# A change to a kernel

A Trainium2 kernel in raw Bass. Each change is traced through the code before it is run; then its result is given, and at the end why.

## The inputs

From the reference program:

~~~python
D_MODEL = 1024
BATCH = 1
SEQ = 256
DEPTH = 2
DEC_BATCH = 8
DEC_SEQ = 1
PAST_LEN = 1024
PAGE_SIZE = 128
N_POOL_LAYERS = (DEPTH + 1) // 2
N_NSA_LAYERS = DEPTH // 2
POOL_WINDOWS = (2, 4, 8, 16)
N_POOL_GROUPS = len(POOL_WINDOWS)
POOL_GROUP = D_MODEL // N_POOL_GROUPS
POOL_BUF = max(POOL_WINDOWS) - 1
N_HEADS = 16
HEAD_DIM = D_MODEL // N_HEADS
N_KV_HEADS = 4
GQA = N_HEADS // N_KV_HEADS
CMP_BLOCK = 32
SLC_BLOCK = 64
SLC_TOPK = 16
WINDOW = 512
Q_BLOCK = 64
N_BRANCH = 3
KV_W = N_KV_HEADS * HEAD_DIM
Q_W = N_HEADS * HEAD_DIM
NSA_IN_COLS = Q_W + 6 * KV_W + N_BRANCH * N_HEADS
FORCE_BONUS = 1000.0
D_FF = 3584
N_EXPERTS = 8
TOP_K = 2
EPS = 1e-6
NEG = -1e30
kernel_name = 'pool_nsa_hybrid_decode_step'
_drawn_inputs = setup_inputs
def setup_inputs(seed: int = 0) -> dict:
    key = jax.random.key(seed)
    k = jax.random.split(key, 24)
    f32 = jnp.float32
    n_pages = PAST_LEN // PAGE_SIZE
    n_used = DEC_BATCH * n_pages
    n_phys = n_used + n_used // 4
    win_buf = min(WINDOW, PAST_LEN)
    def nrm(kk, shape, s):
        return jax.random.normal(kk, shape, f32) * s
    page_table = jax.random.permutation(k[5], n_phys)[:n_used].astype(jnp.int32).reshape(DEC_BATCH, n_pages)
    return {
        'x_prompt': nrm(k[0], (BATCH, SEQ, D_MODEL), 1.0),
        'x_sample': nrm(k[1], (DEC_BATCH, DEC_SEQ, D_MODEL), 1.0),
        'state_pool': nrm(k[2], (N_POOL_LAYERS, DEC_BATCH, POOL_BUF, D_MODEL), 1.0),
        'cache_kv': nrm(k[3], (N_NSA_LAYERS, n_phys, PAGE_SIZE, 4, N_KV_HEADS, HEAD_DIM), 1.0),
        'state_win': nrm(k[4], (N_NSA_LAYERS, DEC_BATCH, win_buf, 2, N_KV_HEADS, HEAD_DIM), 1.0),
        'page_table': page_table,
        'norm_mix': 1.0 + nrm(k[6], (DEPTH, D_MODEL), 0.05),
        'w_pool': nrm(k[7], (N_POOL_LAYERS, N_POOL_GROUPS, POOL_GROUP, POOL_GROUP), POOL_GROUP ** -0.5),
        'pool_scale': 0.5 + nrm(k[8], (N_POOL_LAYERS, D_MODEL), 0.05),
        'w_nsa_in': nrm(k[9], (N_NSA_LAYERS, D_MODEL, NSA_IN_COLS), D_MODEL ** -0.5),
        'w_cmp_k': (1.0 + nrm(k[10], (N_NSA_LAYERS, CMP_BLOCK, N_KV_HEADS), 0.1)) / CMP_BLOCK,
        'w_cmp_v': (1.0 + nrm(k[11], (N_NSA_LAYERS, CMP_BLOCK, N_KV_HEADS), 0.1)) / CMP_BLOCK,
        'w_nsa_out': nrm(k[12], (N_NSA_LAYERS, Q_W, D_MODEL), Q_W ** -0.5),
        'norm_ffn': 1.0 + nrm(k[13], (DEPTH, D_MODEL), 0.05),
        'w_ffn_gate': nrm(k[14], (N_POOL_LAYERS, D_MODEL, D_FF), D_MODEL ** -0.5),
        'w_ffn_up': nrm(k[15], (N_POOL_LAYERS, D_MODEL, D_FF), D_MODEL ** -0.5),
        'w_ffn_down': nrm(k[16], (N_POOL_LAYERS, D_FF, D_MODEL), D_FF ** -0.5),
        'w_router': nrm(k[17], (N_NSA_LAYERS, D_MODEL, N_EXPERTS), D_MODEL ** -0.5),
        'w_moe_gate': nrm(k[18], (N_NSA_LAYERS, N_EXPERTS, D_MODEL, D_FF), D_MODEL ** -0.5),
        'w_moe_up': nrm(k[19], (N_NSA_LAYERS, N_EXPERTS, D_MODEL, D_FF), D_MODEL ** -0.5),
        'w_moe_down': nrm(k[20], (N_NSA_LAYERS, N_EXPERTS, D_FF, D_MODEL), D_FF ** -0.5),
        'norm_final': 1.0 + nrm(k[21], (D_MODEL,), 0.05),
    }
def setup_inputs(seed=0):
    import zlib
    import numpy as np
    out = dict(_drawn_inputs(seed))
    spreads = {}
    factors = {'w_cmp_k': 8.0, 'w_cmp_v': 6.163}
    for name, (base, spread) in spreads.items():
        noise = np.random.default_rng([zlib.crc32(name.encode()), seed]).standard_normal(out[name].shape)
        drawn = base * np.exp(spread * noise) if base else spread * noise
        out[name] = __import__('jax').numpy.asarray(drawn.astype(out[name].dtype))
    for name, factor in factors.items():
        out[name] = (out[name] * factor).astype(out[name].dtype)
    return out
~~~

## The kernel

This version passes the check below. Parts that the changes do not touch are left out, as marked.

~~~python
from contextlib import ExitStack
import numpy as np
import concourse.bass as bass
from concourse import mybir
F32 = mybir.dt.float32
I32 = mybir.dt.int32
U32 = mybir.dt.uint32
ALU = mybir.AluOpType
ACT = mybir.ActivationFunctionType
AX = mybir.AxisListType.X
P = 128
D = 1024
# ... lines 13 to 15 left out
T = TP + TS
# ... lines 17 to 35 left out
NE = 8
# ... lines 37 to 41 left out
TT = T // 3
CT = 32
# ... lines 44 to 46 left out
CAP = NT * CT
# ... lines 48 to 51 left out
NTC = 3
# ... lines 53 to 55 left out
LOOP0 = NE - 1
# ... lines 57 to 64 left out
def constants():
# ... lines 66 to 68 left out
    out["ident"] = np.eye(P)
# ... lines 70 to 94 left out
    out["before"] = p[:, None] < np.arange(TT)[None, :]
# ... lines 96 to 101 left out
    out["token"] = p[:, None] + TT * np.arange(NTC)[None, :]
# ... lines 103 to 111 left out
    before = np.zeros((P, TS))
# ... lines 113 to 120 left out
class Steps:
    def __init__(self, eng, sem):
        self.eng, self.sem, self.n, self.per, self.it = eng, sem, 0, 0, None
    def __call__(self, ins):
        ins.then_inc(self.sem, 1)
        self.n += 1
    def settle(self):
        if self.it is None:
            self.eng.wait_ge(self.sem, self.n)
        else:
            self.eng.wait_ge(self.sem, self.it * self.per + self.n)
# ... lines 132 to 140 left out
def build(nc, x_prompt, x_sample, state_pool, cache_kv, state_win, page_table, norm_mix, w_pool, pool_scale,
# ... lines 142 to 146 left out
    with ctx:
        def sb(name, shape, dt=F32):
            return ctx.enter_context(nc.sbuf_tensor(name, shape, dt))
        def sem(name):
            return ctx.enter_context(nc.semaphore(name))
        mm = nc.tensor.matmul
# ... lines 153 to 157 left out
        def K(name, rows=P):
            a, n = cols[name]
            return cst[0:rows, a:a + n]
        ident = K("ident")
        ones = K("ones")
# ... lines 163 to 179 left out
        banks = ctx.enter_context(nc.psum_tensor("banks", [P, 8, 512], F32))
# ... lines 181 to 246 left out
        (_, xn_f, xe_f, msg_f, mh_f, ynat, Pm_f, Gm_f, GT, lg_f, l2_f, eq_f, oh1_f, oh2_f, sel_f, gate_f,
# ... lines 248 to 254 left out
        Pm, Gm = (a.rearrange("p (j s) -> p j s", j=NTC) for a in (Pm_f, Gm_f))
# ... lines 256 to 265 left out
        rows_of = sb("rows_of", [P, 1], U32)
# ... lines 267 to 271 left out
        eps = sb("eps", [P, 1])
        consts_in, vecs_in, xin, xsin, states_in, wpool_in, band_in, small_in, wcmp_in = (
            sem(n) for n in ("consts_in", "vecs_in", "xin", "xsin", "states_in", "wpool_in", "band_in", "small_in",
                             "wcmp_in"))
        tile_in = [sem(f"tile_in{s}") for s in range(NK)]
        kv_in = [sem(f"kv_in{k}") for k in range(12)]
        stage_in = [sem(f"stage_in{i}") for i in range(3)]
        stored, rows_moved = sem("stored"), sem("rows_moved")
        g_in, rows_ready = sem("g_in"), sem("rows_ready")
        xt_ps, xt_act, xt_dve, tok_sums, tok_root, vec_ps, vec_sb, wkT_ps, wkT_sb, wb_ready = (
            sem(n) for n in ("xt_ps", "xt_act", "xt_dve", "tok_sums", "tok_root", "vec_ps", "vec_sb", "wkT_ps", "wkT_sb",
                             "wb_ready"))
        sq_ready, sq_added, ms_ready, rms_ready, h_ready = (sem(n) for n in (
            "sq_ready", "sq_added", "ms_ready", "rms_ready", "h_ready"))
        band_ready, pool_ps, pool_act, pool_dve, mixed, pool_added = (sem(n) for n in ("band_ready", "pool_ps", "pool_act", "pool_dve", "mixed", "pool_added"))
        gu_ps, silu_done, hid_done, down_ps, ffn_added = (sem(n) for n in (
            "gu_ps", "silu_done", "hid_done", "down_ps", "ffn_added"))
        proj_ps, gate_scaled, proj_dve, nat_ps, nat_act, nat_dve, gates_ps, gate_e, gates_ready = (sem(n) for n in (
            "proj_ps", "gate_scaled", "proj_dve", "nat_ps", "nat_act", "nat_dve", "gates_ps", "gate_e", "gates_ready"))
        qz_zero, qz_ready, cp_ready, vcp_ps, vcp_sb, rep_ps, vcz_ready, cs_ps, cs_in, cs_exp, cs_w = (
            sem(n) for n in ("qz_zero", "qz_ready", "cp_ready", "vcp_ps", "vcp_sb", "rep_ps", "vcz_ready", "cs_ps",
                             "cs_in", "cs_exp", "cs_w"))
        kt_ps, kt_act, kt_dve, sc_done, comp_ps, comp_read, picked_all, xc_ps, kc_act, kc_dve, kc_used = (sem(n) for n in (
            "kt_ps", "kt_act", "kt_dve", "sc_done", "comp_ps", "comp_read", "picked_all", "xc_ps", "kc_act", "kc_dve", "kc_used"))
        dec_max, dec_exp, imp_in, imp_ps, gd_ps, dec_sum, dec_scaled, cr_sb, vd_ps = (sem(n) for n in (
            "dec_max", "dec_exp", "imp_in", "imp_ps", "gd_ps", "dec_sum", "dec_scaled", "cr_sb", "vd_ps"))
        ps_ps, ps_in, ps_max, ps_exp, pw_ready, pt_ps, pt_sb, pv_done, o_sb = (sem(n) for n in (
            "ps_ps", "ps_in", "ps_max", "ps_exp", "pw_ready", "pt_ps", "pt_sb", "pv_done", "o_sb"))
        pdt_ps, pdt_sb, od_sb, wo_ps, wo_added = (sem(n) for n in ("pdt_ps", "pdt_sb", "od_sb", "wo_ps", "wo_added"))
        xn_ps, xn_act, xn_dve, lg_ps, top_gap, top_exp, sel_ready, pos_ps, table_ready = (sem(n) for n in (
            "xn_ps", "xn_act", "xn_dve", "lg_ps", "top_gap", "top_exp", "sel_ready", "pos_ps", "table_ready"))
        P_ready, G_ready, xe_ps, xe_sb, tile_used, mgu_ps, msilu, mhid, mt_sb = (sem(n) for n in (
            "P_ready", "G_ready", "xe_ps", "xe_sb", "tile_used", "mgu_ps", "msilu", "mhid", "mt_sb"))
        gt_ps, gt_sb, yn_sb, so_ps, so_added, yt_ps, y_ready, y_stored = (sem(n) for n in (
            "gt_ps", "gt_sb", "yn_sb", "so_ps", "so_added", "yt_ps", "y_ready",
# ... lines 307 to 313 stand in the diff
        Q_TILE0 = KV_TILE0 + 3
        O_TILE0 = Q_TILE0 + 2
        assert O_TILE0 + 2 == USES_BEFORE * NSLOT
        N_PROJ = 21
        ROUNDS = 12
        def slot_view(s, shape):
            if shape == "up":
                return ring[:, s, :].rearrange("p (c f) -> p c f", c=NC)
            return ring[:, s, :].rearrange("p (q n) -> p q n", q=FS)
        def extra(s):
            return 16 if s in (O_TILE0 % NSLOT, (O_TILE0 + 1) % NSLOT) else 0
        def wait_tile(eng, t):
            eng.wait_ge(tile_in[t % NSLOT], 16 * (t // NSLOT + 1) + (16 if t >= O_TILE0 else 0))
        def wait_expert_tile(eng, i, kind, k):
            old = 0 if k >= NSLOT else 16 * USES_BEFORE + extra(k)
            eng.wait_ge(tile_in[k], i * (16 * 3) + (old + 16 * (kind + 1)))
        def ffn_tile(wg, wu, wd, j):
            g, kind = divmod(j, 3)
            if kind < 2:
                w = (wg, wu)[kind]
                return w.rearrange("(c p) f -> p c f", p=P)[:, :, g * FG:(g + 1) * FG], "up"
            return wd.rearrange("(q p) n -> p q n", p=P)[:, g * FS:(g + 1) * FS, :], "down"
        ring_f = ring[:, :, :].rearrange("p s n -> p (s n)")
        def expert_view(kind, k):
            if kind != DOWN:
                return ring_f[:, 4 * HW * k:4 * HW * (k + 1)]
            part, q = divmod(k, 4)
            n = PART_R[part] * D
            at = part * 4 * PART_R[0] * D + q * n
            return ring_f[:, at:at + n]
        def used(i, kind, k):
            return i * EXPERT_TILES + (kind * NK + k + 1)
        def tiles_before(i):
            if isinstance(i, int):
                return sum(ITEM_TILES[:i])
            return i * LT + (sum(ITEM_TILES[:LOOP0]) - LOOP0 * LT)
        def part_tiles_before(i):
            if isinstance(i, int):
                return 2 * sum(n - 1 for n in ITEM_TILES[:i])
            return i * (2 * (LT - 1)) + 2 * (sum(n - 1 for n in ITEM_TILES[:LOOP0]) - LOOP0 * (LT - 1))
        def turned_before(i):
            if isinstance(i, int):
                return 2 * sum(ITEM_TILES[:i])
            return i * (2 * LT) + 2 * (sum(ITEM_TILES[:LOOP0]) - LOOP0 * LT)
# ... lines 358 to 372 left out
        def _(sp):
# ... lines 374 to 473 left out
            def expert_tile(i, kind, k, weights):
# ... lines 475 to 478 left out
                elif not isinstance(i, int) or i > 0:
# ... lines 480 to 499 left out
            def chosen(i):
                return sp.value_load(items[0:1, i:i + 1] if isinstance(i, int) else items[0:1, bass.ds(i, 1)],
                                     min_val=0, max_val=NR * NE - 1)
            sp.wait_ge(table_ready, 1)
            for i in range(1, LOOP0):
# ... lines 505 to 507 left out
            with sp.Fori(LOOP0, count) as i:
# ... lines 509 to 511 left out
            for j in range(NTC):
                sp.wait_ge(y_ready, j + 1)
                n = min(TT, TP - j * TT)
                sp.dma_start(y_prompt[0, j * TT:j * TT + n], yout[0:n, j, :]).then_inc(y_stored, 16)
            sp.dma_start(y_sample.rearrange("b q d -> (b q) d"), yout[n:TT, NTC - 1, :]).then_inc(y_stored, 16)
# ... lines 517 to 519 left out
        def _(gp):
# ... lines 521 to 564 left out
            gp.dma_start(h_rows.rearrange("(j p) d -> p j d", p=TT), xn[0:TT]).then_inc(stored, 16)
            def fetch_rows(i, nt):
                gp.wait_ge(rows_sb, i + 1)
                gp.wait_ge(xe_ps, i + 1)
                gp.indirect_dma_start(out=xg[0:CT * nt, :], out_offset=None, in_=h_rows,
                                      in_offset=bass.IndirectOffsetOnAxis(ap=rows_of[0:CT * nt, 0:1], axis=0)
                                      ).then_inc(xg_in, 16)
            gp.wait_ge(stored, 16 * 10)
            for i in range(LOOP0):
                fetch_rows(i, ITEM_TILES[i + 1])
            gp.wait_ge(xg_in, 16 * LOOP0)
            gp.dma_start(g_final[0:TT, :], bc(norm_final, 0, TT)).then_inc(xg_in, 16)
        @block.tensor
        def _(pe):
# ... lines 579 to 592 left out
            for c in range(NC):
                for j in range(2):
                    tr(banks[:, c, j * P:(j + 1) * P], x_nat[:, j, c * P:(c + 1) * P], ident)
                tr(banks[:, c, TP:T], samp[0:TS, c * P:(c + 1) * P], ident[0:TS, 0:TS]).then_inc(xt_ps, 1)
            pe.wait_ge(vecs_in, 6 * 16)
            pe.wait_ge(xt_dve, 1)
            tr(banks[:, 0, 0:48], vec_rows[:, :], ident[0:48, 0:48]).then_inc(vec_ps, 1)
# ... lines 600 to 675 left out
            for g in range(NG + 1):
# ... lines 677 to 680 left out
                if g == 0:
# ... lines 682 to 684 left out
                    for a in range(2):
                        last = mm(banks[:, 4, 64 * a:64 * (a + 1)], K("k_rows", NKV)[:, P * a:P * (a + 1)],
# ... lines 687 to 721 left out
            for a in range(2):
                last = tr(banks[0:NCMP_P, 7, P * a:P * (a + 1)], vcp[:, a, :], ident)
            last.then_inc(vcp_ps, 1)
            pe.wait_ge(proj_dve, 12)
            for w in range(9):
# ... lines 727 to 732 left out
                for c in range(4):
                    last = tr(banks[0:rows, 4 + w % 4, c * P:(c + 1) * P], zkv[:, 4 * quad + c, j * P:j * P + rows],
                              ident)
# ... lines 736 to 738 left out
            for j in range(3):
                rows = P if j < 2 else TS
                last = tr(banks[0:rows, 5, 48 * j:48 * (j + 1)], gz[0:48, j * P:j * P + rows], ident[0:48, 0:48])
            last.then_inc(gates_ps, 1)
            mm(banks[:, 2, 0:KVW], K("blk_of", NCMP_P), vcn_p[0:NCMP_P, :], start=True, stop=True).then_inc(rep_ps, 1)
            pe.wait_ge(picked_all, 2 * TS)
            for b in range(TS):
                last = tr(banks[:, b // 4, P * (b % 4):P * (b % 4 + 1)],
                          cmp_rows[:, 2 * b:2 * b + 2].rearrange("p m d -> p (m d)"), ident)
# ... lines 748 to 763 left out
            def prompt_compressed_rows():
                pe.wait_ge(cr_sb, 1)
                for n in range(4):
                    last = tr(banks[:, 1, P * n:P * (n + 1)], pc_turned[:, P * n:P * (n + 1)], ident)
# ... lines 768 to 778 left out
            def key_round(r):
# ... lines 780 to 782 left out
                for i in range(4):
                    if r:
                        pe.wait_ge(kt_dve if i % 2 else kt_act, 2 * (r - 1) + i // 2 + 1)
                    for c in range(4):
                        last = tr(banks[:, 4 + i, P * c:P * (c + 1)], kpart[p][:, i, c, P * a:P * (a + 1)], ident)
# ... lines 788 to 806 left out
            for r in range(ROUNDS):
# ... lines 808 to 815 left out
                if r == 3:
                    pe.wait_ge(gates_ready, 1)
                    pe.wait_ge(dec_max, 1)
                    mm(banks[:, 3, 64:112], K("spread_b", TS), gn[0:TS, 2, :], start=True, stop=True).then_inc(gd_ps, 1)
                if r == 5:
                    pe.wait_ge(imp_in, 1)
                    mm(banks[:, 3, 0:NSLC_D], K("same_kv"), sm16[:, 0:NSLC_D], start=True, stop=True).then_inc(imp_ps, 1)
            score_round(ROUNDS - 1)
            pe.wait_ge(cs_w, 1)
            for i in range(2):
                last = tr(banks[:, 7, P * i:P * (i + 1)], pcp_f[:, P * i:P * (i + 1)], ident)
# ... lines 827 to 842 left out
            def prompt_transposes(pair):
                m, a, g, i = where(pair)
                for k2 in range(2):
# ... lines 846 to 849 left out
                    for r in range(2):
                        for t in range(i + 1):
                            at = (r * (i + 1) + t) * P
                            last = tr(banks[:, 2 + k2, at:at + P], PR[:, n % 8, r, t * P:(t + 1) * P], ident)
# ... lines 854 to 872 left out
            def compressed_value_rows():
                for b in range(TS):
                    x, z = divmod(b, 2)
                    for a in range(2):
                        last = mm(banks[32 * x:32 * (x + 1), 6, KVW * z + P * a:KVW * z + P * (a + 1)],
                                  vcT[b // 4][:, b % 4, a], ident, start=True, stop=True, skip_group_check=True)
                last.then_inc(pdt_ps, 1)
            def compressed_weight_columns():
                pe.wait_ge(imp_in, 1)
                for x in range(4):
                    last = mm(banks[32 * x:32 * (x + 1), 3, 0:32], sc_c, ident[:, 32 * x:32 * (x + 1)],
                              start=True, stop=True, skip_group_check=True)
                last.then_inc(pdt_ps, 1)
            def selected_weight_columns():
                pe.wait_ge(dec_scaled, 1)
                for c in range(8):
                    last = tr(banks[:, c // 4, (c % 4) * P:(c % 4 + 1) * P], sc_s[:, c * P:(c + 1) * P], ident)
                    if c % 4 == 3:
                        last.then_inc(pdt_ps, 1)
            def window_weight_columns():
                pe.wait_ge(dec_scaled, 2)
                for c in range(4):
                    last = tr(banks[:, 7, c * P:(c + 1) * P], sc_w[:, c * P:(c + 1) * P], ident)
                last.then_inc(pdt_ps, 1)
            def own_weight_columns():
                pe.wait_ge(pdt_sb, 6)
                for r in range(2):
                    last = tr(banks[0:TS, 7, P * r:P * (r + 1)], pn[:, r, :], ident)
# ... lines 901 to 927 left out
            def decode_outputs():
                pe.wait_ge(od_nat, 1)
                for n in range(4):
                    last = tr(banks[:, 7, P * n:P * (n + 1)], odn[:, P * n:P * (n + 1)], ident)
# ... lines 932 to 956 left out
            def after_out(c):
# ... lines 958 to 960 left out
                for j in range(NTC):
                    last = mm(banks[0:TT, 7, NE * j:NE * (j + 1)], xw[:, c, j * TT:(j + 1) * TT], router[:, c, :],
# ... lines 963 to 972 left out
                for j in range(NTC):
                    last = tr(banks[0:TT, 1 + j, (c % 4) * P:(c % 4 + 1) * P], xw[:, c, j * TT:(j + 1) * TT], ident)
# ... lines 975 to 989 left out
            for j in range(NTC):
                last = tr(banks[0:TT, 0, j * P:(j + 1) * P], rms[:, j * TT:(j + 1) * TT], ident)
# ... lines 992 to 994 left out
            for j in range(NTC):
                for q in range(j + 1):
                    mm(banks[0:TT, 6, 32 + NE * j:32 + NE * (j + 1)],
                       K("before", TT) if q == j else ones[0:TT, 0:TT], sel[0:TT, q], start=(q == 0), stop=(q == j))
            for q in range(NTC):
                last = mm(banks[:, 6, 64:64 + NE], ones[0:TT, :], sel[0:TT, q], start=(q == 0), stop=(q == NTC - 1))
            last.then_inc(pos_ps, 1)
            def gather(nt):
                cap = CT * nt
                for c in range(NC):
                    if c == 4:
                        last.then_inc(xe_half, 1)
                    for j in range(NTC):
                        last = mm(banks[:, 4 + 3 * (c // 4), (c % 4) * cap:(c % 4 + 1) * cap],
                                  xn[0:TT, j, c * P:(c + 1) * P], Pm[0:TT, j, 0:cap], start=(j == 0), stop=(j == NTC - 1))
                last.then_inc(xe_ps, 1)
            def rows_of_next(i):
                pe.wait_ge(P_ready, i + 2)
                for j in range(NTC):
                    for t in range(LT):
                        for hf in range(2):
                            q = 2 * hf + t
                            last = mm(banks[CT * q:CT * (q + 1), 4, :], Pm[0:TT, j, CT * t:CT * (t + 1)],
                                      xn[0:TT, j, 512 * hf:512 * (hf + 1)], start=(j == 0), stop=(j == NTC - 1),
                                      skip_group_check=True)
                last.then_inc(xe_ps, 1)
            def turn_next(i):
                pe.wait_ge(rows_sb, i * 1 + 1)
                for b in range(4):
                    last = tr(banks[:, 5, P * b:P * (b + 1)], xg[:, P * b:P * (b + 1)], ident)
                last.then_inc(xe_ps, 1)
            def turn_rows(i, nt):
                cap = CT * nt
                pe.wait_ge(xg_in, i * 16 + 16)
                for c in range(NC):
                    last = tr(banks[:, 4 + c // 4, (c % 4) * cap:(c % 4 + 1) * cap],
                              xg[0:cap, c * P:(c + 1) * P], ident[0:cap, 0:cap])
                last.then_inc(xe_ps, 1)
            keep_clock(2, 4)
            pe.wait_ge(xn_act, 5)
            pe.wait_ge(xn_dve, 1)
            pe.wait_ge(P_ready, 1)
            gather(ITEM_TILES[0])
            mm(banks[:, 5, 0:P], ones, ident, start=True, stop=True).then_inc(so_ps, NC)
            def products(kind, c, t, w):
                for part in range(2):
                    for q in range(4):
                        cols = w[:, PART_AT[part]:PART_AT[part] + 4 * PART_W[part]]
                        last = mm(banks[CT * q:CT * (q + 1), 2 * t + part, 0:PART_W[part]], xe[:, c, CT * t:CT * (t + 1)],
                                  cols.rearrange("p (j s e) -> p s j e", j=4, s=4)[:, q], start=(c == 0), stop=(c == NC - 1),
                                  skip_group_check=True)
                return last
            def gate_stage(i, first, nt, before):
                if not first:
                    pe.wait_ge(mt_sb, turned_before(i))
                for c in range(NC):
                    if first and c % 4 == 0:
                        pe.wait_ge(xe_sb, c // 4 + 1)
                    if c == 0 and not first:
                        pe.wait_ge(xe_sb, i * 2 + 2)
                    wait_expert_tile(pe, i, GATE, c)
                    for t in range(nt):
                        last = products(GATE, c, t, expert_view(GATE, c))
                        if c == NC - 1 and t < nt - 1:
                            last.then_inc(mgu_ps, 1)
# ... lines 1060 to 1065 stand in the diff
                    for t in range(nt):
                        if c == 0:
                            pe.wait_ge(msilu, tiles_before(i) + (t + 1))
                        last = products(UP, c, t, expert_view(UP, c))
                        if c == NC - 1 and t < nt - 1:
                            last.then_inc(mgu_ps, 1)
                    last.then_inc(tile_used, 1)
# ... lines 1073 to 1090 stand in the diff
                for r in range(PART_R[part]):
                    for n in range(4 * places[0], 4 * places[1]):
                        place, q = divmod(n, 4)
                        t, h = (q % 2, 2 * (q // 2) + place) if place < 2 else (2, (q + 2) % 4)
                        at = PART_W[0] * part + CT * (PART_R[part] * q4 + r)
                        last = mm(banks[CT * q:CT * (q + 1), 6 + place // 2, 256 * (place % 2):256 * (place % 2 + 1)],
                                  mh[:, t, at:at + CT], w[:, r, 256 * h:256 * (h + 1)],
                                  start=(k == 0 and r == 0 and place != 1), stop=(k == NK - 1 and r == PART_R[1] - 1),
# ... lines 1099 to 1120 stand in the diff
                    if not isinstance(i, int) and 2 <= k < 6:
                        for w in ((0, 1), (2,), (3,), (4, 5))[k - 2]:
                            if w == 5:
                                pe.wait_ge(xe_sb, i * 2 + 4)
                            rows_of_x(w)
            def scatter(i, nt, c):
                if c == 0:
                    pe.wait_ge(gt_sb, i + 1 if isinstance(i, int) else i * 2 + (2 - LOOP0))
                    pe.wait_ge(yn_sb, i + 1 if isinstance(i, int) else i * 2 + (2 - LOOP0))
                if c >= 2:
                    pe.wait_ge(so_added, i * NC + (NC + c - 1))
                for q in range(4):
                    at = c * P + CT * q
                    last = mm(banks[CT * q:CT * (q + 1), 6 + c % 2, 0:T], ynat[0:CT * nt, at:at + CT], GT[0:CT * nt, :],
                              start=True, stop=True, skip_group_check=True)
                last.then_inc(so_ps, 1)
            def rows_of_x(w):
                j, hf = divmod(w, 2)
                for c in range(4):
                    mm(banks[0:TT, w, c * P:(c + 1) * P], xT[:, 4 * hf + c, j * TT:(j + 1) * TT], ident,
                       start=(c == 0), stop=(c == 3), skip_group_check=True)
            def item(i, first, nt, before, after):
                gate_stage(i, first, nt, before)
                up_stage(i, first, nt, after)
                down_stage(i, nt, after)
            for i in range(LOOP0):
                item(i, i == 0, ITEM_TILES[i], ITEM_TILES[i - 1], ITEM_TILES[i + 1])
            pe.wait_ge(table_ready, 1)
            count = pe.value_load(n_items[0:1, 0:1], min_val=NE, max_val=MAXI)
            with pe.Fori(LOOP0, count) as i:
                item(i, False, LT, NT, LT)
                keep_clock(1, 7)
                pe.wait_ge(gt_sb, i * 2 + (2 - LOOP0))
                pe.wait_ge(yn_sb, i * 2 + (1 - LOOP0))
            for j in range(NTC):
                mm(banks[0:TT, 2 * j, :], GT[0:64, j * TT:(j + 1) * TT], ynat[0:64, 0:512],
                   start=False, stop=True, skip_group_check=True).then_inc(yt_ps, 1)
                mm(banks[0:TT, 2 * j + 1, :], GT2[64:P, j * TT:(j + 1) * TT], ynat[64:P, 512:1024],
                   start=False, stop=True, skip_group_check=True).then_inc(yt_ps, 1)
        @block.scalar
        def _(act):
# ... lines 1162 to 1182 left out
            for c in range(5, NC):
                act.wait_ge(xt_ps, c + 1)
                nc.scalar.copy(xT[:, c], banks[:, c, 0:T]).then_inc(xt_act, 1)
# ... lines 1186 to 1200 left out
            for w in range(0, 9, 2):
# ... lines 1202 to 1204 left out
                nc.scalar.copy(dst, banks[0:(P if j < 2 else TS), 4 + w % 4, :]).then_inc(nat_act, 1)
# ... lines 1206 to 1209 left out
            for dst, x in ((kcT[0], 0), (vcT[0], 1)):
                for hf in range(2):
                    v = banks[HD * hf:HD * (hf + 1), 0, :].rearrange("p (b n s a k) -> p b a n s k", b=4, n=16, s=2, a=2)
                    for k2 in range(2):
                        nc.scalar.copy(dst[HD * k2:HD * (k2 + 1), :, :, 16 * hf:16 * (hf + 1)], v[:, :, :, :, x, k2]
                                       ).then_inc(kc_act, 1)
            for r in range(ROUNDS):
                for i in (0, 2):
# ... lines 1218 to 1220 left out
                    nc.scalar.copy(KT[:, r % 2, i], banks[:, 4 + i, :]).then_inc(kt_act, 1)
                if r == 0:
                    act.wait_ge(cs_ps, 1)
                    nc.scalar.copy(pc_turned, banks[:, 1, :]).then_inc(cr_sb, 1)
# ... lines 1225 to 1234 left out
            nc.scalar.copy(pcT, banks[:, 7, 0:TP]).then_inc(pdt_sb, 1)
            act.wait_ge(pdt_ps, 2)
            nc.scalar.copy(vcn, banks[:, 6, :].rearrange("p (z n) -> p z n", z=2)).then_inc(pdt_sb, 1)
            act.wait_ge(pdt_ps, 3)
            nc.scalar.copy(PcT, banks[:, 3, 0:32]).then_inc(pdt_sb, 1)
            for q in range(2):
                act.wait_ge(pdt_ps, q + 4)
                nc.scalar.copy(hT[:, 2 + 2 * q:4 + 2 * q, 0:2 * P], banks[:, q, :].rearrange("p (m n) -> p m n", m=2)
# ... lines 1243 to 1245 left out
            for p in range(18):
# ... lines 1247 to 1254 left out
                if p >= 2:
                    width = 2 * P * (p % 2 + 1)
                    for q in (2 * p - 4, 2 * p - 3):
# ... lines 1258 to 1260 left out
                        nc.scalar.copy(PT[q % 4][:, 0:width], banks[:, 2 + q % 2, 0:width]).then_inc(pt_sb, 1)
                if p == 3:
                    act.wait_ge(pdt_ps, 6)
                    nc.scalar.copy(PwT_f, banks[:, 7, :]).then_inc(pdt_sb, 1)
                if p == 5:
                    act.wait_ge(pdt_ps, 7)
                    nc.scalar.copy(PnT_f[0:TS, :], banks[0:TS, 7, 0:2 * P]).then_inc(pdt_sb, 1)
                if p == 14:
                    act.wait_ge(vd_ps, 13)
                    nc.scalar.copy(odn, banks[:, 6, :]).then_inc(od_nat, 1)
            def rows_out(hf, j):
                nc.scalar.copy(xn[0:TT, j, 512 * hf:512 * (hf + 1)], banks[0:TT, 1 + j, :]).then_inc(xn_act, 1)
            for c in range(NC):
                act.wait_ge(wo_added, c + 1)
                fn(sq[:, c], xT[:, c], ACT.Square).then_inc(sq_ready, 1)
                if c == 4:
                    act.wait_ge(xn_ps, 1)
                    for j in range(NTC):
                        rows_out(0, j)
            act.wait_ge(ms_ready, 3)
            fn(rms[:, :], banks[:, 0, 0:T], ACT.Sqrt, bias=eps[:, 0:1], scale=1.0 / D).then_inc(rms_ready, 1)
            act.wait_ge(xn_ps, 2)
            for j in range(2):
                rows_out(1, j)
            act.wait_ge(top_gap, 1)
            fn(one[0:TT, 6:9], one[0:TT, 6:9], ACT.Exp).then_inc(top_exp, 1)
            def xe_copies(nt, first=False):
                cap = CT * nt
                for hf in range(2):
                    if first:
                        act.wait_ge(xe_ps if hf else xe_half, 1)
                    nc.scalar.copy(xe[:, 4 * hf:4 * hf + 4, 0:cap],
                                   banks[:, 4 + (3 if first else 1) * hf, 0:4 * cap].rearrange("p (c s) -> p c s", c=4)).then_inc(xe_sb, 1)
            xe_copies(ITEM_TILES[0], True)
            def item(i, nt, after):
                for t in range(nt):
                    if t < nt - 1:
                        act.wait_ge(mgu_ps, part_tiles_before(i) + (t + 1))
                    else:
                        act.wait_ge(tile_used, used(i, GATE, NK - 1))
                    for part in range(2):
                        a = PART_W[0] * part
                        last = fn(msg[:, t, a:a + PART_W[part]], banks[:, 2 * t + part, 0:PART_W[part]], ACT.Silu)
                    last.then_inc(msilu, 1)
# ... lines 1305 to 1313 stand in the diff
                if isinstance(i, int):
                    act.wait_ge(xe_ps, i + 2)
                    xe_copies(after)
                else:
                    act.wait_ge(xe_ps, i * 2 + (LOOP0 + 3 - 2 * LOOP0))
                    turned = banks[:, 5, :].rearrange("p (c h s) -> p c h s", c=4, h=2)
                    for hf in range(2):
                        nc.scalar.copy(xe[:, 4 * hf:4 * hf + 4, 0:CT * LT], turned[:, :, hf]).then_inc(xe_sb, 1)
                act.wait_ge(tile_used, i * EXPERT_TILES + EXPERT_TILES)
                for hf in range(2):
                    if hf and not isinstance(i, int):
                        act.wait_ge(gt_sb, i * 2 + (2 - LOOP0))
                    last = nc.scalar.copy(ynat[0:64, 512 * hf:512 * (hf + 1)], banks[64 * hf:64 * (hf + 1), 6, :])
                    if hf == 0 and not isinstance(i, int):
                        last.then_inc(yn_sb, 1)
                if nt == 3:
                    for h in range(4):
                        q = (h + 2) % 4
                        last = nc.scalar.copy(ynat[64:96, 256 * h:256 * (h + 1)], banks[CT * q:CT * (q + 1), 7, 0:256])
                last.then_inc(yn_sb, 1)
            for i in range(LOOP0):
                item(i, ITEM_TILES[i], ITEM_TILES[i + 1])
            act.wait_ge(table_ready, 1)
            count = act.value_load(n_items[0:1, 0:1], min_val=NE, max_val=MAXI)
            with act.Fori(LOOP0, count) as i:
                item(i, LT, LT)
            for j in range(NTC):
                act.wait_ge(yt_ps, 2 * j + 2)
                fn(y_sq[0:TT], banks[0:TT, Y_PAIRS[j]:Y_PAIRS[j] + 2, :], ACT.Square, accum_out=y_ss[0:TT, j:j + 1]
                   ).then_inc(sq_ready, 1)
                act.wait_ge(sq_ready, 3 * NC + j + 1)
                fn(y_rms[0:TT, j:j + 1], y_ss[0:TT, j:j + 1], ACT.Sqrt, bias=eps[0:TT, 0:1], scale=1.0 / D
                   ).then_inc(rms_ready, 1)
        @block.vector
        def _(dve):
# ... lines 1349 to 1413 left out
            def pick_own(m):
# ... lines 1415 to 1417 left out
                tt(picked.rearrange("p (x d) -> p x d", x=8), banks[:, 7, :].rearrange("p (x d) -> p x d", x=8),
                   bc(K("own_sk"), 2, HD), ALU.mult).then_inc(comp_read, 1)
                dve.wait_ge(comp_read, m + 1)
                red(cmp_rows[:, m], picked.rearrange("p (x d) -> p d x", x=8), AX, ALU.add).then_inc(picked_all, 1)
            for g in range(NG + 1):
                if g == 1:
                    dve.wait_ge(wkT_ps, 1)
                    V.tensor_copy(wkT[:, :, :, :].rearrange("p a s c -> p (a s c)"), banks[:, 4, 0:128]).then_inc(wkT_sb, 1)
                    tt(wb[:, :, :], bc(wn[:, :, :].rearrange("p s k -> p (s k)"), 1, 4), bc(K("quarter"), 2, 8), ALU.mult
# ... lines 1427 to 1513 left out
            def compressed_softmax():
                dve.wait_ge(cs_ps, 2)
                for i in range(2):
                    for a in range(2):
                        pcv, cbv = (v.rearrange("p (i a k g n) -> p i a k g n", i=2, a=2, k=2, g=GQA)[:, i, a]
                                    for v in (pcp_f, K("cmp_bias")))
# ... lines 1520 to 1525 left out
            def repeat_values():
                dve.wait_ge(rep_ps, 1)
                for a in range(2):
                    src = bc(banks[:, 2, P * a:P * (a + 1)].rearrange("p (k d) -> p k d", k=2), 1, GQA)
                    mask = bc(K("head_of")[:, 8 * a:8 * (a + 1)].rearrange("p (g k) -> p g k", g=GQA), 3, HD)
                    tt(vcz[:, 4 * a:4 * (a + 1)].rearrange("p g (k d) -> p g k d", k=2), src, mask, ALU.mult
                       ).then_inc(vcz_ready, 1)
            def compressed_weights():
                dve.wait_ge(cs_exp, 1)
                for i in range(2):
                    step(tt(pcp[:, i], pcp[:, i], bc(K("cmp_mask")[:, 8 * i:8 * (i + 1)], 1, NH), ALU.mult))
# ... lines 1537 to 1555 left out
            slope = K("slope")
            def decode_compressed():
                dve.wait_ge(kc_used, 1)
                step(tt(pn[:, :, :], banks[:, 3, 0:2 * TS].rearrange("p (r b) -> p r b", r=2), bc(K("is_b"), 1, 2),
                        ALU.mult))
                step(stt(sc_c, K("dist_c"), slope, banks[:, 3, 32:32 + NCMP_D], ALU.mult, ALU.add))
# ... lines 1562 to 1566 left out
            def decode_importance():
                dve.wait_ge(gd_ps, 1)
                step(tt(gd, banks[:, 3, 64:112].rearrange("p (r h) -> p r h", r=3), bc(K("is_head"), 1, 3), ALU.mult))
# ... lines 1570 to 1581 left out
            def decode_choice():
                dve.wait_ge(imp_ps, 1)
                step(tt(sm16[:, 16:32], banks[:, 3, 0:NSLC_D], K("forced"), ALU.add))
# ... lines 1585 to 1587 left out
                step(stt(sm16[:, 32:48], sm16[:, 16:32], sm[:, 7:8], K("order"), ALU.is_equal, ALU.mult))
# ... lines 1589 to 1593 left out
            def selected_scores(hf):
                dve.wait_ge(sc_done, 4 * (hf + 1))
                step(stt(sc_s[:, 512 * hf:512 * (hf + 1)], K("dist_d")[:, 512 * hf:512 * (hf + 1)], slope,
# ... lines 1597 to 1605 left out
            def selected_sum():
# ... lines 1607 to 1611 left out
                ts(pn[:, 0, :], K("is_b"), sc_s[:, PAST:PAST + 1], sm[:, 11:12], ALU.mult, ALU.mult).then_inc(dec_sum, 1)
            def window_max():
                dve.wait_ge(sc_done, ROUNDS)
                step(stt(sc_w[:, 0:WIN], K("dist_d")[:, PAST - WIN:], slope, banks[:, 2, :], ALU.mult, ALU.add))
# ... lines 1616 to 1619 left out
            def window_sum():
# ... lines 1621 to 1625 left out
                ts(pn[:, 1, :], K("is_b"), sc_w[:, WIN:WIN + 1], sm[:, 12:13], ALU.mult, ALU.mult).then_inc(dec_sum, 1)
# ... lines 1627 to 1662 left out
            def prompt_max(n):
# ... lines 1664 to 1668 left out
                stt(PR[:, n % 8, :, 0:width], bc(K("dist_p")[:, TP - width:TP], 1, 2), float(SLOPES[hd]),
# ... lines 1670 to 1717 left out
            R = slice(0, TT)
# ... lines 1719 to 1723 left out
            order3 = bc(K("e_order", TT), 1, NTC)
# ... lines 1725 to 1748 left out
            V.tensor_copy(xn[0:TT, 2, 512:1024], banks[0:TT, 3, :]).then_inc(xn_dve, 1)
# ... lines 1750 to 1765 left out
            def places(code, nt):
                cap = CT * nt
                for j in range(NTC):
                    last = ts(Pm[R, j, 0:cap], K("iota_s", TT)[:, 0:cap], posc[R, j, bass.ds(code, 1)], None, ALU.is_equal)
                last.then_inc(P_ready, 1)
            for j in range(NTC):
                last = ts(Pm[R, j, 0:CT * ITEM_TILES[0]], K("iota_s", TT)[:, 0:CT * ITEM_TILES[0]], posc[R, j, 0:1], rs3[R, j:j + 1],
                          ALU.is_equal, ALU.mult)
            last.then_inc(P_ready, 1)
# ... lines 1775 to 1785 left out
            step(stt(key, cnt, float(NE), K("key_add", 1), ALU.mult, ALU.add))
            step(tt(over.rearrange("o (r e) -> o r e", r=NR - 1), bc(cnt, 1, NR - 1),
                    K("over_min", 1).rearrange("o (r e) -> o r e", r=NR - 1), ALU.is_gt))
# ... lines 1789 to 1797 left out
            step.settle()
            step(tt(same, bc(turn8, 2, NE), bc(key, 1, NE), ALU.is_equal))
            step(tt(flags, over, picks, ALU.mult))
            step.settle()
            step(tt(same, same, bc(K("e_index", 1), 1, NE), ALU.mult))
            step(tt(codes, flags, K("over_code", 1), ALU.mult))
            step(red(ovr[0:1, 320:321], flags, AX, ALU.add))
            step.settle()
            step(red(items_f[0:1, 0:NE], same, AX, ALU.add))
            step(V.max(items_f[0:1, NE:2 * NE], codes))
            step(ts(ovr[0:1, 321:322], ovr[0:1, 320:321], float(NE), None, ALU.add))
            step.settle()
            V.tensor_copy(items[0:1, :], items_f[0:1, 0:MAXI + 1]).then_inc(so_added, NC)
            dve.wait_ge(so_added, NC)
            V.tensor_copy(n_items[0:1, :], ovr[0:1, 321:322]).then_inc(table_ready, 1)
            dve.wait_ge(table_ready, 1)
            step.settle()
            def code_of(i):
                return dve.value_load(items[0:1, i:i + 1] if isinstance(i, int) else items[0:1, bass.ds(i, 1)],
                                      min_val=0, max_val=NR * NE - 1)
            def weighted_places(code, nt):
                cap = CT * nt
                for j in range(NTC):
                    last = ts(Gm[R, j, 0:cap], K("iota_s", TT)[:, 0:cap], posc[R, j, bass.ds(code, 1)],
                              gxc[R, j, bass.ds(code, 1)], ALU.is_equal, ALU.mult)
                last.then_inc(G_ready, 1)
            dve.wait_ge(xe_ps, 1)
            for j in range(NTC):
                ts(xn[R, j], xn[R, j], rs3[R, j:j + 1], None, ALU.mult).then_inc(xn_norm, 1)
            def scattered(i):
                for c in range(NC):
                    dve.wait_ge(so_ps, i * NC + (NC + c + 1))
                    tt(xT[:, c], banks[:, 6 + c % 2, 0:T], xT[:, c], ALU.add).then_inc(so_added, 1)
            def item(i, first, nt, after):
                if not first:
# ... lines 1833 to 1843 stand in the diff
                def turn(t, part, n):
                    a, w = PART_W[0] * part, PART_W[part]
                    dve.wait_ge(mhid, turned_before(i) + n)
                    V.transpose(mh[:, t, a:a + w].rearrange("p (j r s) -> p j r s", j=4, s=CT),
                                msg[:, t, a:a + w].rearrange("p (j f r) -> p j r f", j=4, f=CT)).then_inc(mt_sb, 1)
                for t in range(nt):
                    dve.wait_ge(msilu, tiles_before(i) + (t + 1))
                    if t < nt - 1:
                        dve.wait_ge(mgu_ps, part_tiles_before(i) + (nt + t))
                    else:
                        dve.wait_ge(tile_used, used(i, UP, NK - 1))
                    hidden(t, 0)
                    turn(t, 0, t + 1)
                for t in range(nt):
                    hidden(t, 1)
                for t in range(nt):
                    turn(t, 1, nt + t + 1)
                if not isinstance(i, int):
                    dve.wait_ge(tile_used, i * EXPERT_TILES + EXPERT_TILES)
                    V.tensor_copy(ynat[64:P, 512:1024], banks[64:P, 6, :]).then_inc(gt_sb, 1)
            for i in range(LOOP0):
                item(i, i == 0, ITEM_TILES[i], ITEM_TILES[i + 1] if i + 1 < LOOP0 else LT)
            count = dve.value_load(n_items[0:1, 0:1], min_val=NE, max_val=MAXI)
            with dve.Fori(LOOP0, count) as i:
                item(i, False, LT, LT)
            dve.wait_ge(xg_in, 16 * (LOOP0 + 1))
            for j in range(NTC):
                dve.wait_ge(rms_ready, 4 + j)
                step(V.reciprocal(y_rstd[R, j:j + 1], y_rms[R, j:j + 1]))
                step.settle()
                stt(yout[R, j].rearrange("p (h d) -> p h d", h=2), banks[R, Y_PAIRS[j]:Y_PAIRS[j] + 2, :],
                    y_rstd[R, j:j + 1], g_final[R, :].rearrange("p (h d) -> p h d", h=2), ALU.mult, ALU.mult).then_inc(y_ready, 1)
INPUTS = ["x_prompt", "x_sample", "state_pool", "cache_kv", "state_win", "page_table", "norm_mix", "w_pool",
          "pool_scale", "w_nsa_in", "w_cmp_k", "w_cmp_v", "w_nsa_out", "norm_ffn", "w_ffn_gate", "w_ffn_up",
          "w_ffn_down", "w_router", "w_moe_gate", "w_moe_up", "w_moe_down", "norm_final"]
# ... lines 1879 to 1897 left out
~~~

## The check

Each version is built for the chip and then run in the instruction-level simulator with its race detector on. The run must end, and the outputs must be finite and agree with the reference within bounds. A version can fail by a data race, a semaphore race, a deadlock, NaN or inf, wrong values, a read of memory that it has not written, or a refusal by the build. The simulator fills memory that was never written with NaN and refuses most reads of bytes that still belong to an earlier tile.

## Change 1, to the kernel above

~~~diff
--- before.py
+++ after.py
@@ -307,7 +307,7 @@
             "y_stored"))
         od_nat, odt_ps = sem("od_nat"), sem("odt_ps")
         xw_ready, rt_ps, xn_norm = sem("xw_ready"), sem("rt_ps"), sem("xn_norm")
-        rows_sb, xg_in, xe_half = sem("rows_sb"), sem("xg_in"), sem("xe_half")
+        rows_sb, rows_ps, xg_in, xe_half = sem("rows_sb"), sem("rows_ps"), sem("xg_in"), sem("xe_half")
         ident_in = sem("ident_in")
         dve_steps, filled, wq_ready = sem("dve_steps"), sem("filled"), sem("wq_ready")
         KV_TILE0 = DENSE_TILES
@@ -1060,6 +1060,11 @@
                     last.then_inc(tile_used, 1)
                     if not first:
                         scatter(i - 1, before, c)
+            def weight_columns(nt):
+                for j in range(NTC):
+                    last = mm(banks[0:CT * nt, 7, j * TT:(j + 1) * TT], Gm[0:TT, j, 0:CT * nt], ident[0:TT, 0:TT],
+                              start=True, stop=True)
+                last.then_inc(gt_ps, 1)
             def up_stage(i, first, nt, after):
                 for c in range(NC):
                     wait_expert_tile(pe, i, UP, c)
@@ -1073,18 +1078,19 @@
                     if c == 2:
                         if not first:
                             pe.wait_ge(so_added, i * NC + NC)
-                        pe.wait_ge(G_ready, i + 1)
-                        if isinstance(i, int):
-                            pe.wait_ge(P_ready, i + 2)
-                            for j in range(NTC):
-                                last = mm(banks[0:CT * after, 6, 400:401], Pm[0:TT, j, 0:CT * after],
-                                          K("token", TT)[:, j:j + 1], start=(j == 0), stop=(j == NTC - 1))
-                        for j in range(NTC):
-                            last = mm(banks[0:CT * nt, 7, j * TT:(j + 1) * TT], Gm[0:TT, j, 0:CT * nt], ident[0:TT, 0:TT],
-                                      start=True, stop=True)
-                        last.then_inc(gt_ps, 1)
+                        if not isinstance(i, int):
+                            pe.wait_ge(G_ready, i + 1)
+                            weight_columns(nt)
                     if c == 3 and not isinstance(i, int):
                         rows_of_next(i)
+                if isinstance(i, int):
+                    pe.wait_ge(P_ready, i + 2)
+                    for j in range(NTC):
+                        last = mm(banks[0:CT * after, 7, 400:401], Pm[0:TT, j, 0:CT * after],
+                                  K("token", TT)[:, j:j + 1], start=(j == 0), stop=(j == NTC - 1))
+                    last.then_inc(rows_ps, 1)
+                    pe.wait_ge(G_ready, i + 1)
+                    weight_columns(nt)
             def down_products(k, nt, places):
                 part, q4 = divmod(k, 4)
                 w = expert_view(DOWN, k).rearrange("p (r n) -> p r n", n=D)
@@ -1099,22 +1105,23 @@
                                   skip_group_check=True)
                 return last
             def down_stage(i, nt, after):
-                if isinstance(i, int):
-                    pe.wait_ge(rows_sb, i + 1)
-                pe.wait_ge(gt_sb, i + 1 if isinstance(i, int) else i * 2 + (1 - LOOP0))
+                if not isinstance(i, int):
+                    pe.wait_ge(gt_sb, i * 2 + (1 - LOOP0))
                 pe.wait_ge(mt_sb, turned_before(i) + 2)
                 for k in range(NK):
                     wait_expert_tile(pe, i, DOWN, k)
                     if k == 0 and nt == 3:
                         down_products(k, nt, (0, 2))
                         pe.wait_ge(mt_sb, turned_before(i) + 3)
+                        pe.wait_ge(rows_sb, i + 1)
+                        pe.wait_ge(gt_sb, i + 1)
                         last = down_products(k, nt, (2, 3))
                     else:
                         if k == 2:
                             pe.wait_ge(mt_sb, turned_before(i) + 2 * nt)
                         last = down_products(k, nt, (0, nt))
                     last.then_inc(tile_used, 1)
-                    if k == 3 and isinstance(i, int):
+                    if k == 6 and isinstance(i, int):
                         turn_rows(i, after)
                     if k == 3 and not isinstance(i, int):
                         turn_next(i)
@@ -1305,9 +1312,11 @@
                 if not isinstance(i, int):
                     fn(y_rms[0:TT, 0:1], eps[0:TT, 0:1], ACT.Sqrt)
                 if isinstance(i, int):
+                    act.wait_ge(rows_ps, i + 1)
+                    act.wait_ge(xg_in, i * 16)
+                    nc.scalar.copy(rows_of[0:CT * after, :], banks[0:CT * after, 7, 400:401]).then_inc(rows_sb, 1)
                     act.wait_ge(gt_ps, i + 1)
-                    act.wait_ge(xg_in, i * 16)
-                    nc.scalar.copy(rows_of[0:CT * after, :], banks[0:CT * after, 6, 400:401]).then_inc(rows_sb, 1)
+                    nc.scalar.copy(GT[0:CT * nt, :], banks[0:CT * nt, 7, 0:T]).then_inc(gt_sb, 1)
                 else:
                     act.wait_ge(xe_ps, i * 2 + (LOOP0 + 2 - 2 * LOOP0))
                     nc.scalar.copy(xg[:, 0:512], banks[:, 4, :]).then_inc(rows_sb, 1)
@@ -1833,11 +1842,11 @@
                     scattered(i - 1)
                 weighted_places(code_of(i), nt)
                 places(code_of(i + 1), after)
-                dve.wait_ge(gt_ps, i + 1)
                 if not isinstance(i, int):
+                    dve.wait_ge(gt_ps, i + 1)
                     V.memset(GT[CT * LT:CAP, :], 0.0)
                     V.tensor_copy(GT2[64:P, :], banks[0:64, 7, 0:T])
-                V.tensor_copy(GT[0:CT * nt, :], banks[0:CT * nt, 7, 0:T]).then_inc(gt_sb, 1)
+                    V.tensor_copy(GT[0:CT * nt, :], banks[0:CT * nt, 7, 0:T]).then_inc(gt_sb, 1)
                 def hidden(t, part):
                     a, w = PART_W[0] * part, PART_W[part]
                     tt(msg[:, t, a:a + w], msg[:, t, a:a + w], banks[:, 2 * t + part, 0:w], ALU.mult).then_inc(mhid, 1)
~~~

### Trace

1. The diff, hunk by hunk:
 - Semaphores: adds `rows_ps`.
 - PE: `weight_columns(nt)` holds the three matmuls Gm → bank 7, columns 0:264, with `gt_ps`.
 - `up_stage`: at c == 2, only dynamic items still wait for `G_ready` and emit weight columns. Static items do it after all UP chunks: Pm × token → bank 7 column 400 (was bank 6), increment `rows_ps`, wait `G_ready`, then weight columns.
 - `down_stage`: static waits on `rows_sb` and `gt_sb` stay only for nt == 3, before place 2. `turn_rows` moves from k == 3 to k == 6.
 - ACT, static: waits `rows_ps` and `xg_in`, copies bank 7 column 400 to `rows_of`, waits `gt_ps`, copies bank 7 to GT and increments `gt_sb`.
 - DVE: the `gt_ps` wait and the GT copy become dynamic only.

2. Do the semaphore counts still fit? `rows_ps` gets one increment per static item, and ACT waits `i + 1`: 1 at i=0, 4 at i=3, 7 at i=6. `gt_ps` also rises once per item. Static `gt_sb` reaches 7, now from ACT. In the first dynamic item, i=7, `scatter(6)` waits 6*2+(2-7) = 7. DVE then adds 1, giving 8, and `down_stage` waits 14+1-7 = 8. The closing DVE copy makes 9, equal to `i * 2 + (2 - LOOP0)`. The numbers agree.

3. Does the change of incrementing engine make a semaphore race? DVE raises `gt_sb` to 8 only after `scattered(6)`. That needs `so_ps` from `scatter(6)`, which PE issued after its wait for `gt_sb` 7. The ACT increments come first.

4. Can it deadlock? In a static item PE finishes UP after `msilu` for each tile. ACT supplies those Silu increments before it waits `rows_ps`. `P_ready` i+2 and `G_ready` i+1 come from DVE ahead of its `hidden` waits. At i=0 the initial placement gives `P_ready` 1 and `places(code_of(1), after)` gives 2. In the down stage, `rows_sb` and `gt_sb` depend only on work PE has already issued, and gp's `xe_ps` wait of i+1 is met by the previous turn. `turn_rows` at k=6 waits `xg_in` 16(i+1), while ACT's later wait on `xe_ps` i+2 follows its two copies. No cycle appears.

5. Gm and Pm reuse with the DVE `gt_ps` wait gone: item i+1 writes Gm after `scattered(i)`. Its `so_ps` counts come from PE matmuls behind `weight_columns` of item i and behind the wait on `gt_sb`. The Trainium skill's TensorE page says matmuls complete in program order. The token matmuls that read Pm are ahead as well. Reuse is ordered.

6. GT: ACT writes rows 0:CT*nt at item i. The earlier readers are the matmuls of `scatter(i-1)` in the gate stage, before this item's `gt_ps` on PE. The next reader waits on `gt_sb`. That closes this buffer. ACT may read PSUM and write SBUF, and the shapes [CT*nt, 264] match.

7. Bank 6 in the down stage without the waits: for nt == 2, places 0 and 1 give `6 + place // 2` = 6 only. The token column has left bank 6. Its previous users in `scattered(i-1)` are covered by `pe.wait_ge(so_added, i * NC + NC)` at c == 2. For nt == 3, place 2 writes bank 7, and both `rows_sb` and `gt_sb` are waited on first. These writes are safe.

8. `turn_rows` writes banks 4 and 5. For nt == 3 tile 2 also uses them, and `hidden` must have read them. The k == 2 wait on `mt_sb` for 2*nt turns covers that, and k == 6 is later. ACT's xe copy waits on `xe_ps`.

9. Bank 7 between the two static groups, run by hand at i=0. PE writes column 400 on partitions 0:CT*after for j = 0, 1, 2, and the last matmul has `last.then_inc(rows_ps, 1)`. Next on PE is `pe.wait_ge(G_ready, i + 1)`, then `weight_columns(nt)` writes bank 7, columns 0:88, 88:176 and 176:264, partitions 0:CT*nt. Meanwhile ACT passes `act.wait_ge(rows_ps, i + 1)` and `xg_in` ≥ 0 and reads `banks[0:CT * after, 7, 400:401]`.

10. Does something order that ACT read against the weight matmuls? `G_ready` comes from DVE's `weighted_places`, issued before `places`, so it depends on nothing that ACT does after `rows_ps`. DVE increments `G_ready` i+1 ahead of `P_ready` i+2, so PE's wait normally holds already. `rows_sb`, which would mark the read finished, is awaited by PE only in the nt == 3 branch, after the weight matmuls. ACT does not await `gt_ps` until after the read. The two are concurrent.

11. Do disjoint columns save it? Column 400 and columns 0:264 share no byte, but both lie in bank 7 and both start at partition 0, so they share at least quadrant 0. The Trainium skill's PSUM page states that two engines on one bank and quadrant at the same time collide even at disjoint columns, and that semaphores must guard by bank × quadrant. The old form separated them: the token in bank 6 and the weights in bank 7, with both reads after `gt_ps`. The same pattern repeats at i=3 and i=6.

12. The second ACT read of bank 7, the GT copy, follows `gt_ps`. PE then writes bank 7 only after `gt_sb`, in place 2 or in the next scatter. That one is guarded.

13. Weighing: counts, buffer reuse and termination hold. The one fault is the TensorE write to bank 7 beside the ScalarE read of `rows_of`'s source in the same bank and quadrant. It is unordered from item 0, and likely to overlap because PE goes on at once. The values would match at byte level, so a detector blind to banks is the remaining way through. The forecast is a PSUM bank conflict, reported as a data race.

Verdict before the run: it fails with a data race (chance of passing: 10 in 100).

### Result

The version failed with a data race.

~~~text
PsumBankConflict: PSUM bank conflict (core 0): Activation READ(banks) and the earlier PE WRITE(banks) both use PSUM bank 7, partitions 0-31, and nothing orders them: the earlier instruction is PE instruction #2218 and engine Activation is only synchronized with PE instructions through #2215.
Prior Instruction I-6920 :  PE Matmult out=[dt.float32@banks_set+3760:[[4096, 96], [1, 88]]] in=[dt.float32@cst_set:[[2888, 88], [1, 88]], dt.float32@arena_set+12832:[[15800, 88], [1, 96]]] start_tensor_calc=True stop_tensor_calc=True tile_size=(128, 128) tile_position=(0, 0)  update:S[gt_ps]++1
Current Instruction I-12850 : ACT TensorCopy wait:S[xg_in]>=0 out=[dt.uint32@rows_of_set:[[1, 64], [1, 1]]] in=[dt.float32@banks_set+3984:[[4096, 64], [1, 1]]]  update:S[rows_sb]++1
~~~

## Trying a fix

Steps 10 and 11 found this: PE #2218, the third weight matmul, writes bank 7 column 176 onward (3760) beside ACT's read of column 400 (3984); `rows_ps` syncs ACT only through #2215. ACT must await `gt_ps` first; a PE wait on `rows_sb` would bring back a stall.

~~~diff
--- before.py
+++ after.py
@@ -1315,6 +1315,6 @@
                     act.wait_ge(rows_ps, i + 1)
                     act.wait_ge(xg_in, i * 16)
+                    act.wait_ge(gt_ps, i + 1)
                     nc.scalar.copy(rows_of[0:CT * after, :], banks[0:CT * after, 7, 400:401]).then_inc(rows_sb, 1)
-                    act.wait_ge(gt_ps, i + 1)
                     nc.scalar.copy(GT[0:CT * nt, :], banks[0:CT * nt, 7, 0:T]).then_inc(gt_sb, 1)
                 else:
~~~

Both ACT reads of bank 7 now follow all six matmuls, and the next write there waits on `gt_sb`, with `rows_sb` too when nt is 3. No count changes. PE reaches `gt_ps` without needing `rows_sb`, so no cycle arises. The weight matmuls clear only bits, leaving column 400 intact. A second hazard hidden by the first, around the moved `turn_rows` or the dropped DVE wait, is the remaining risk, judged modest. Chance of passing: 85 in 100.

The patched version passed the check.

The run confirms that the swap removes the conflict in the simulator; the patched version was not run on a chip. It cures the fault. "ACT must await `gt_ps` first" is too strong: as the same sentence shows, PE could wait for `rows_sb` before `weight_columns(nt)`. The swap gives up the early `rows_of` copy beside the weight matmuls, and the `rows_ps` wait is now implied by `gt_ps`.

## Why change 1 failed

The rule is in the Trainium skill's PSUM page: two engines must not use one bank × quadrant at once, even at disjoint columns. Before the change, separate banks and a `gt_ps` wait ahead of both reads protected these lines. An overlap on a chip (not run) raises `PSUM_COLLISION` and can give the reader wrong data, here the row indices in `rows_of`.

The trace in hindsight. The forecast was right. Steps 9 to 11 decided it, and they hold.

Step 4 is loose in one place: at i = 0 gp's `xe_ps` wait of 1 is met by `gather`, not by a previous turn. Recounted: `gt_sb` 7, 8, 9 around i = 7; `rows_ps` 1 to 7; `P_ready` 2 at i = 0; weight columns 0:88, 88:176, 176:264.

The result settles the last doubt of step 13: for two engines' accesses to PSUM the detector judges by bank and partition group, not bytes. The patched version keeps both groups in bank 7 and keeps `rows_ps`; its pass shows no second fault in the simulator from the moved `turn_rows` or the dropped DVE wait. The values of `ITEM_TILES` and `LT` stand in left-out lines; steps 9 to 11 do not need them beyond the partition counts, which the message shows.

To carry over. When a change splits one PSUM hand-over into two and puts both results in one bank × quadrant, check that the reader of the first waits for the matmuls of the second, or that PE waits for the read; disjoint columns in one bank × quadrant do not separate two engines.
